# A change to a kernel

A Trainium2 kernel in raw Bass. Each change is traced through the code before it is run; then its result is given, and at the end why.

## The inputs

From the reference program:

~~~python
D_MODEL = 2048
BATCH = 1
SEQ = 256
DEPTH = 1
MIX_WIDTH = D_MODEL
DIFF_WIDTH = MIX_WIDTH // 2
MLA_WIDTH = MIX_WIDTH - DIFF_WIDTH
DH_DIFF = 64
DV_DIFF = 2 * DH_DIFF
H_DIFF = DIFF_WIDTH // DV_DIFF
QK_NOPE = 128
QK_ROPE = 64
QK_HEAD = QK_NOPE + QK_ROPE
V_MLA = 128
H_MLA = MLA_WIDTH // V_MLA
Q_LORA = 512
KV_LORA = 256
ROPE_THETA = 10000.0
D_FF = ((8 * D_MODEL + 3 * 256 - 1) // (3 * 256)) * 256
REL_BUCKETS = 32
REL_MAX_DIST = 128
Q_BLOCK = 128
EPS = 1e-6
Q_DIFF_COLS = H_DIFF * 2 * DH_DIFF
K_DIFF_COLS = H_DIFF * 2 * DH_DIFF
V_DIFF_COLS = H_DIFF * DV_DIFF
IN_COLS = Q_DIFF_COLS + K_DIFF_COLS + V_DIFF_COLS + Q_LORA + KV_LORA + QK_ROPE
N_MEM = 256
BRANCH_W = 1024
N_BRANCH = 3
CHUNK = 128
SG_GROUPS = 8
SG_GROUP_W = BRANCH_W // SG_GROUPS
SSM_GROUP_W = 16
SSM_GROUPS = BRANCH_W // SSM_GROUP_W
SSM_STATE = 64
XA_HEADS = 4
XA_HEAD_DIM = BRANCH_W // XA_HEADS
N_IN = 7 * BRANCH_W + N_BRANCH * D_MODEL
DT_MIN = 1e-3
DT_MAX = 1e-1
EIG_CLIP = 1e-4
def setup_inputs(seed=0):
    out = dict(first_inputs(seed))
    for name, value in second_inputs(seed + 1).items():
        if name != "x":
            out[name + "_2"] = value
    return out
def setup_inputs(seed=0):
    import zlib
    import numpy as np
    out = dict(_drawn_inputs(seed))
    spreads = {}
    factors = {'g_norm1': 8.0,
     'g_q_diff': 8.0,
     'g_k_diff': 8.0,
     'lambda_vecs': 8.0,
     'g_subln': 23.774,
     'g_q_a': 8.0,
     'g_kv_a': 8.0,
     'g_q_mla': 8.0,
     'g_k_mla': 8.0,
     'g_norm2': 7.068,
     'mem_norm_g_2': 41.711,
     'sg_ln_g_2': 42.456,
     'sg_ln_b_2': 64.0,
     'ssm_a_re_2': 64.0,
     'ssm_a_im_2': 26.352,
     'ssm_log_dt_2': 27.616,
     'ssm_b_re_2': 35.032,
     'ssm_b_im_2': 37.008,
     'ssm_c_re_2': 36.416,
     'ssm_c_im_2': 37.72,
     'glu_w_2': 27.0,
     'glu_b_2': 64.0,
     'pre_norm_g_2': 4.963,
     'post_norm_g_2': 8.0,
     'sg_w_2': 2.723,
     'sg_b_2': 8.0,
     'ssm_d_2': 8.0}
    for name, (base, spread) in spreads.items():
        noise = np.random.default_rng([zlib.crc32(name.encode()), seed]).standard_normal(out[name].shape)
        drawn = base * np.exp(spread * noise) if base else spread * noise
        out[name] = __import__('jax').numpy.asarray(drawn.astype(out[name].dtype))
    for name, factor in factors.items():
        out[name] = (out[name] * factor).astype(out[name].dtype)
    return out
~~~

## The kernel

This version passes the check below. Parts that the changes do not touch are left out, as marked.

~~~python
from contextlib import ExitStack, contextmanager
import numpy as np
import concourse.bass as bass
from concourse import mybir
F32 = mybir.dt.float32
F32R = mybir.dt.float32r
ALU = mybir.AluOpType
ACT = mybir.ActivationFunctionType
AXX = mybir.AxisListType.X
P = 128
SEQ = 256
TT = SEQ // P
# ... lines 13 to 16 left out
HD = 8
# ... lines 18 to 69 left out
class Place:
    SERIES = ("raw", "ring", "fold", "unit", "block", "chunk", "ada", "head", "norm", "tanh", "high", "link")
# ... lines 72 to 75 left out
    def at(self, series, ahead=0):
        v = self.n[series] + ahead
        return v if self.i is None or not self.per.get(series) else self.i * self.per[series] + v
    def step(self, series, k=1):
        self.n[series] += k
# ... lines 81 to 88 left out
    def link(self, ins):
        ins.then_inc(self.sem, 1)
        self.step("link")
        self.engine.wait_ge(self.sem, self.at("link"))
# ... lines 93 to 96 left out
        before = dict(self.n)
# ... lines 98 to 106 left out
def build(nc, t, out):
    ctx = ExitStack()
    with ctx:
        def sb(name, shape, dt=F32, stack=ctx):
            return stack.enter_context(nc.sbuf_tensor(name, shape, dt))
# ... lines 112 to 127 left out
        turned = sb("turned", [P, 2, W])
# ... lines 129 to 138 left out
        small = sb("small", [P, 2, 16])
# ... lines 140 to 151 left out
        with ExitStack() as ph:
# ... lines 153 to 161 left out
            rb_rows = sb("rb_rows", [32, HD], stack=ph)
# ... lines 163 to 167 left out
        with ExitStack() as ph:
# ... lines 169 to 173 left out
            stT = sb("stT", [P, 2, 2, W], stack=ph)
# ... lines 175 to 178 left out
            rtmp = sb("rtmp", [P, TT, HD, 32], stack=ph)
            q_pe = sb("q_pe", [P, TT, HD, 64], stack=ph)
# ... lines 181 to 184 left out
            bias_t = sb("bias_t", [P, HD, TT, SEQ], stack=ph)
        scaled_mla = lg[:, :, 1, 0:2 * P].rearrange("p s (a n) -> p s a n", a=TT)
# ... lines 187 to 235 left out
        psum = ctx.enter_context(nc.psum_tensor("psum", [P, 8, W], F32))
        line_dram = nc.dram_tensor("rel_line", (HD, P, W), F32, kind="Internal").ap()
# ... lines 238 to 242 left out
        pair_taken = [sem("pair0_taken"), sem("pair1_taken")]
        tile_full, tile_high = sem("tile_full"), sem("tile_high")
        tile_free = [sem("tile0_free"), sem("tile1_free")]
        chunks_turned, chunks_high, chunks_taken = sem("chunks_turned"), sem("chunks_high"), sem("chunks_taken")
# ... lines 247 to 249 left out
        act_link, dve_link, pool_link = sem("act_link"), sem("dve_link"), sem("pool_link")
# ... lines 251 to 259 left out
        head_staged, head_turned, head_taken, head_scored = (sem("head_" + n) for n in ("staged", "turned", "taken", "scored"))
        head_max, head_exp, head_mixed, head_wT, head_wT_taken = (sem("head_" + n) for n in ("max", "exp", "mixed", "wT", "wT_taken"))
        head_out, head_scaled, head_oT, head_high, head_done = (sem("head_" + n) for n in ("out", "scaled", "oT", "high", "done"))
# ... lines 263 to 282 left out
        block = ctx.enter_context(nc.Block())
        @block.sync
        def _(sp):
# ... lines 286 to 320 left out
            ahead = first_weights()
            load("bbbbgggg", ahead)
            load("b" * KD)
            for m in range(3):
                load(B2, ahead)
            load(G8 + G8, ahead)
            for b in range(1, 7):
                load(B7, ahead)
            load("gbgbgg", ahead)
# ... lines 330 to 334 left out
            for b in range(4):
                if b == 0:
                    src = walk("w_out", 0, 0, W)
                    load(S0, src)
                    sp.wait_ge(head_done, 2 + 16)
# ... lines 340 to 380 left out
        def _(pe):
# ... lines 382 to 385 left out
            pe.sem_inc(pair_taken[0], 1)
            pe.sem_inc(pair_taken[1], 1)
            pe.sem_inc(chunks_taken, 2)
            pe.sem_inc(ada_taken, 1)
            pe.sem_inc(head_done, 2)
            pe.sem_inc(tanh_used, 1)
            def turn(srcs, rows=P):
                bank = 4 + pl.slot("chunk", 2)
                pe.wait_ge(chunks_taken, pl.at("chunk", 1))
# ... lines 395 to 398 left out
                pl.step("chunk")
# ... lines 400 to 402 left out
            def operand_ready():
                pe.wait_ge(chunks_taken, pl.at("chunk", 2))
            def banks_free():
                operand_ready()
                pe.wait_ge(pair_taken[0], (pl.n["block"] + 1) // 2 + 1)
                pe.wait_ge(pair_taken[1], pl.n["block"] // 2 + 1)
# ... lines 409 to 411 left out
            def multiply(seg):
                for kind in seg:
# ... lines 414 to 419 left out
                    if u == 0:
                        pe.wait_ge(pair_taken[b], pl.at("block", 0) // 2 + 1 if pl.i is None else taken_value(b))
# ... lines 422 to 438 left out
            def sum_ada():
# ... lines 440 to 442 left out
                elif g in RING_AGAIN:
# ... lines 444 to 456 left out
            def turn_and_multiply(x, kinds, ready=None):
                before = pl.n["chunk"]
                operand_ready()
                pe.wait_ge(ada_taken, pl.at("ada", 1))
                def turn_chunk(u):
                    if u >= 4:
                        pe.wait_ge(chunks_taken, 2 + before + u - 3)
# ... lines 464 to 470 left out
                    pl.step("chunk")
# ... lines 472 to 474 left out
                for u in range(8):
                    pe.wait_ge(chunks_taken, 2 + before + u + 1)
# ... lines 477 to 493 left out
            for m in range(3):
# ... lines 495 to 497 left out
                if m == 1:
                    pe.wait_ge(steps_set, 1)
                    bank = 4 + pl.slot("chunk", 2)
                    pe.wait_ge(chunks_taken, pl.at("chunk", 1))
# ... lines 502 to 504 left out
                    pl.step("chunk")
            begin(x_hi, x_lo, 0, 8)
            multiply(G8)
            pe.wait_ge(pair_taken[0], 2 + 1)
# ... lines 509 to 526 left out
            def turn_weights(s, wgt, done, h):
                pe.wait_ge(done, h)
                for kt in range(2):
                    for i in range(TT):
                        last = pe.transpose(psum[:, 4 * s, kt * SEQ + i * P:kt * SEQ + (i + 1) * P],
                                            wgt[:, i * SEQ + kt * P:i * SEQ + (kt + 1) * P], ident[:, :])
                last.then_inc(head_wT, 1)
            def weigh(s, wT, value, h, bank):
                pe.wait_ge(head_wT_taken, h)
                pe.wait_ge(head_done, h)
                for i in range(TT):
                    for kt in range(2):
                        last = pe.matmul(psum[:, bank, i * P:(i + 1) * P], wT[:, kt * SEQ + i * P:kt * SEQ + (i + 1) * P],
                                         value(kt), start=(kt == 0), stop=(kt == 1))
                last.then_inc(head_out, 1)
            def turn_out(s, scaled, h, bank):
                pe.wait_ge(head_scaled, h)
# ... lines 544 to 563 stand in the diff
                        for a in range(TT):
# ... lines 565 to 589 stand in the diff
            for b in range(4):
                begin(c_hi, c_lo, 4, 1)
# ... lines 592 to 598 stand in the diff
                        pe.transpose(psum[:, 4 * s, j * P:(j + 1) * P], staged[:, s, j, :], ident[:, :])
                    for j in range(4):
# ... lines 601 to 635 stand in the diff
                multiply(D_LATE[4 if b == 0 else 0:] if b in (0, 2) else D_EVEN)
                if b % 2:
                    sum_ada()
            def turn_hidden(n):
                pe.wait_ge(hidden_set, n)
                turn_all(hid, 4)
            def ffn_body(seg, n=None, last=False):
                begin(x_hi, x_lo, 0, 8)
                multiply(seg)
                multiply(seg)
                if n is not None:
                    turn_hidden(n)
                if last:
                    sum_ada()
# ... lines 650 to 656 left out
            with pl.loop("ffn", 2, raw=16, unit=16, block=2, chunk=2) as i:
# ... lines 658 to 669 left out
            with pl.loop("ffn2", 4, raw=16, unit=16, block=2, chunk=2) as i:
# ... lines 671 to 677 left out
            def turned_tile(name, srcs):
                to = tile(name)
                for j, src in enumerate(srcs):
                    last = pe.transpose(to[:, j * P:(j + 1) * P], src, ident[:, :])
# ... lines 682 to 684 left out
            def up_to(u):
                while pl.n["unit"] - first < u:
# ... lines 687 to 690 left out
                    elif at >= F_END:
                        if (at - F_END) % 8 == 0:
                            begin(m_hi, m_lo, 0, 8)
                    elif at < XG_END:
                        if at % 8 == 0:
                            begin(x_hi, x_lo, 0, 8)
                    elif BR2_END <= at < GLU_END:
                        if at % 4 == 0:
                            begin(yb_hi, yb_lo, 0, 4)
                    else:
# ... lines 701 to 703 left out
                        elif c == 8:
# ... lines 705 to 717 left out
            def read(k):
                pe.wait_ge(states_set, k + 1)
                to = tile(f"read{k}")
                for f in range(2):
                    for ri in range(2):
                        for q in range(4):
                            rows = slice(32 * q, 32 * q + 32)
                            last = pe.matmul(to[rows, f * SEQ:(f + 1) * SEQ], cT[:, ri, 2 * k + f, rows],
                                             states[:, :, ri, 4 * f + q, :], start=(ri == 0), stop=(ri == 1), skip_group_check=True)
                last.then_inc(tile_full, 1)
            def gate_z(k):
                to = tile(f"z{k}")
                for g in (2 * k, 2 * k + 1):
                    last = pe.matmul(to[:, g % 2 * 256:g % 2 * 256 + 256], sgT[:, g, :], y_x[:, :, g * P:(g + 1) * P],
# ... lines 732 to 736 left out
            def score(h):
                pe.wait_ge(q_turned, h + 1)
                to = tile(f"s{h}")
                for a in range(TT):
                    for j in range(2):
                        last = pe.matmul(to[:, a * SEQ:(a + 1) * SEQ], q_T[:, h % 2, j * SEQ + a * P:j * SEQ + (a + 1) * P],
# ... lines 743 to 747 left out
            def weigh_x(h):
                pe.wait_ge(x_wT_set, h + 1)
                to = tile(f"o{h}")
                for i in range(TT):
                    for kt in range(2):
                        last = pe.matmul(to[:, i * 256:(i + 1) * 256], x_wT[:, h % 2, kt * SEQ + i * P:kt * SEQ + (i + 1) * P],
# ... lines 754 to 771 left out
            pe.wait_ge(chunks_taken, pl.at("chunk", 1))
# ... lines 773 to 903 left out
        def _(act):
# ... lines 905 to 912 left out
            def split(seg, width=W):
                for kind in seg:
                    if kind == "g":
# ... lines 916 to 918 left out
                        act.activation(w_hi[:, s, :, 0:width], raw[:, r, :, 0:width], ACT.Copy).then_inc(hi_ready, 1)
                        pl.step("unit")
                    pl.step("raw")
            def high(hi, scales=None, shifts=None, bank=None):
                c = pl.slot("chunk", 2)
                act.wait_ge(chunks_turned, pl.at("chunk", 1))
                if bank is None:
                    bank = 4 + c
                else:
                    act.wait_ge(chunks_taken, pl.at("chunk", 1))
                if scales is None:
                    src = psum[:, bank, :]
                else:
                    for k in range(2):
                        last = act.activation(turned[:, c, k * SEQ:(k + 1) * SEQ], psum[:, bank, k * SEQ:(k + 1) * SEQ],
                                              ACT.Identity, scale=scales[k], bias=shifts[k] if shifts else 0.0)
                    pl.link(last)
                    src = turned[:, c, :]
                act.activation(hi, src.rearrange("p (k t) -> p k t", t=SEQ), ACT.Copy).then_inc(chunks_high, 1)
                pl.step("chunk")
# ... lines 939 to 945 left out
            def skip_chunks(n):
                pl.step("chunk", n)
            def all_multiplied():
                act.wait_ge(units_multiplied, pl.at("unit", SLOTS))
            def copy_out(dst, beyond, width=W):
                p = pl.slot("block", 2)
                act.wait_ge(units_multiplied, pl.at("unit", SLOTS - beyond))
                act.activation(dst, pair(p)[:, :, 0:width], ACT.Copy).then_inc(pair_taken[p], 1)
# ... lines 954 to 970 left out
            act.wait_ge(chunks_taken, 2 + 1)
# ... lines 972 to 976 left out
            for a in range(TT):
                act.activation(m_tok[:, a, :], m_tok[:, a, :], ACT.Copy, scale=stats[:, 0, a:a + 1]).then_inc(mem_scaled, 1)
# ... lines 979 to 983 left out
            act.wait_ge(chunks_taken, 2 + 2)
# ... lines 985 to 990 left out
            for a in range(TT):
                act.activation(x_tok[:, a, :], x_tok[:, a, :], ACT.Copy, scale=stats[:, 1, a:a + 1]).then_inc(x_scaled, 1)
# ... lines 993 to 1009 left out
            act.wait_ge(chunks_taken, pl.at("chunk", 2))
            def cols_of(b):
                return proj[:, :, b * W:b * W + in_width(b)]
            def evicted():
                act.wait_ge(pair_taken[0], taken_count(0))
                act.wait_ge(pair_taken[1], taken_count(1))
# ... lines 1016 to 1048 left out
            def take_weights(s, dst, h):
                act.wait_ge(head_wT, h)
                act.activation(dst, psum[:, 4 * s, :], ACT.Copy).then_inc(head_wT_taken, 1)
            def begin_diff(ahead):
                for s in range(2):
                    act.wait_ge(head_turned, pl.at("head", ahead + s + 1))
                    act.activation(stT[:, s, 0, 0:SEQ], psum[:, 4 * s, 0:SEQ], ACT.Identity, scale=col("g_q_diff"))
                    act.activation(stT[:, s, 0, SEQ:2 * SEQ], psum[:, 4 * s, SEQ:2 * SEQ], ACT.Identity,
                                   scale=col("g_k_diff")).then_inc(head_taken, 1)
            def weights_diff(ahead):
                for s in range(2):
                    act.wait_ge(head_max, pl.at("head", ahead + s + 1))
                    for c in range(2):
                        for a in range(TT):
                            e = lg[:, s, c, a * SEQ:(a + 1) * SEQ]
# ... lines 1064 to 1070 stand in the diff
                    act.wait_ge(head_out, pl.at("head", s + 1))
                    for a in range(TT):
# ... lines 1073 to 1093 stand in the diff
            for b in range(1, 3):
                split(C_Q[b])
                copy_out(proj[:, :, (b - 1) * W:b * W], 2)
            split("ga")
            copy_out(proj[:, :, 2 * W:3 * W], 1)
            evicted()
            for a in range(TT):
                act.activation(squares[:, a, 0:1536], qm[:, a, :], ACT.Square).then_inc(latent_squared, 1)
            pl.step("norm")
            for b in range(1, 4):
                split("ga")
                copy_out(proj[:, :, (b + 2) * W:(b + 3) * W], 1)
            copy_out(proj[:, :, 6 * W:7 * W], 0)
            evicted()
            for a in range(TT):
                act.activation(lg[:, a, :, :].rearrange("p c (h n) -> p (c h) n", n=P),
                               kvm[:, a, :].rearrange("p (h n) -> p h n", n=256)[:, :, 0:P], ACT.Square).then_inc(latent_squared, 1)
            pl.step("norm")
            def begin_mla(ahead):
                for s in range(2):
# ... lines 1114 to 1120 stand in the diff
                    for a in range(TT):
# ... lines 1122 to 1145 stand in the diff
                for a in range(TT):
                    last = act.activation(to[a], x1[:, a, b * W:(b + 1) * W], ACT.Square, accum_out=part_sums[:, a, b:b + 1])
                pl.link(last)
                act.sem_inc(x1_squared, 1)
            spare = [x1_spare[:, a, :] for a in range(TT)]
            for b in range(4):
                seg = D_LATE if b in (0, 2) else D_EVEN
                split("g" * (seg[:8].count("g") - (4 if b == 0 else 0)))
                if b:
                    square_block(b - 1, b, spare)
                split("g" * seg[8:].count("g"))
            pl.step("block", 4)
            square_block(3, 4, spare)
            pl.step("norm")
# ... lines 1160 to 1164 left out
            def ffn_body(seg, at=None):
                split(seg + seg + S0)
                if at is not None:
                    high_hidden(at)
                    act.wait_ge(chunks_turned, pl.at("chunk", 0))
# ... lines 1170 to 1178 left out
            with pl.loop("ffn", 2, raw=16, unit=16, block=2, chunk=2, tanh=1) as i:
# ... lines 1180 to 1187 left out
            with pl.loop("ffn2", 4, raw=16, unit=16, block=2, chunk=2, tanh=1) as i:
# ... lines 1189 to 1194 left out
            def take(name, dst):
                n = TILE[name]
                act.wait_ge(tile_full, n + 1)
                act.activation(dst, psum[:, 4 + n % 2, :].rearrange("p (k t) -> p k t", t=dst.shape[2]), ACT.Copy).then_inc(
                    tile_free[n % 2], 1)
            def take_high(name, k, hi=yo_hi):
                n = TILE[f"{name}{k}"]
                act.wait_ge(tile_full, n + 1)
                act.activation(hi[:, 2 * k:2 * k + 2, :], psum[:, 4 + n % 2, :].rearrange("p (k t) -> p k t", t=SEQ),
                               ACT.Copy).then_inc(tile_high, 1)
            th = acc[:, :, :]
            def copy_to(dst, ready, b):
# ... lines 1207 to 1210 left out
                last.then_inc(pair_taken[p], 1)
                pl.step("block")
                act.wait_ge(pair_taken[p], taken_count(p))
# ... lines 1214 to 1225 left out
            def branch_gate():
# ... lines 1227 to 1229 left out
                act.sem_inc(pair_taken[p], 1)
                pl.step("block", 2)
            def take_q(h):
                n = TILE[f"q{h}"]
                act.wait_ge(tile_full, n + 1)
                act.activation(q_T[:, h % 2, :], psum[:, 4 + n % 2, :], ACT.Copy).then_inc(tile_free[n % 2], 1)
                act.wait_ge(tile_free[n % 2], n // 2 + 1)
                act.sem_inc(q_turned, 1)
            def exp_x(h):
                n, s = TILE[f"s{h}"], h % 2
                act.wait_ge(x_max, h + 1)
                for a in range(TT):
                    last = act.activation(x_w[:, s, a * SEQ:(a + 1) * SEQ], psum[:, 4 + n % 2, a * SEQ:(a + 1) * SEQ], ACT.Exp,
                                          bias=small[:, s, a:a + 1], scale=SC_X, accum_out=small[:, s, 4 + a:5 + a])
# ... lines 1244 to 1246 left out
            def take_x_weights(h):
                n = TILE[f"w{h}"]
                act.wait_ge(tile_full, n + 1)
                act.activation(x_wT[:, h % 2, :], psum[:, 4 + n % 2, :], ACT.Copy).then_inc(x_wT_set, 1)
# ... lines 1251 to 1373 left out
            for k in range(4):
                act.activation(yb_hi[:, 2 * k:2 * k + 2, :], uT[:, 2 * k:2 * k + 2, :], ACT.Copy, scale=0.5).then_inc(yb_high, 1)
# ... lines 1376 to 1410 left out
        def _(dve):
            pl = Place(dve, "dve", dve_link)
            link = pl.link
            def work(seg, width=W):
                for kind in seg:
# ... lines 1416 to 1422 left out
                    else:
                        g, k = pl.n["fold"] // KD, pl.n["fold"] % KD
                        to, c = sums_of(g), c_act[:, 2, k:k + 1]
# ... lines 1426 to 1436 left out
                        if k:
                            last = dve.scalar_tensor_tensor(to, src, c, to, ALU.mult, ALU.add)
                        else:
                            if before > 0:
                                dve.wait_ge(ada_summed, before)
                            last = dve.tensor_scalar(to, src, c, None, ALU.mult)
# ... lines 1443 to 1458 left out
            def low(hi, lo, from_turned=False, bank=None):
                c = pl.slot("chunk", 2)
                src = turned[:, c, :] if from_turned else psum[:, 4 + c, :]
                dve.wait_ge(chunks_high, pl.at("high", 1))
                dve.tensor_tensor(lo, src.rearrange("p (k t) -> p k t", t=SEQ), hi.bitcast(F32), ALU.subtract).then_inc(chunks_taken, 1)
                pl.step("chunk")
# ... lines 1465 to 1472 left out
            def plain(copies):
                c = pl.slot("chunk", 2)
                dve.wait_ge(chunks_turned, pl.at("chunk", 1))
                for dst, lo, n in copies:
                    last = dve.tensor_copy(dst, psum[:, 4 + c, lo:lo + n])
                last.then_inc(chunks_taken, 1)
                pl.step("chunk")
            plain([(col("c", 0, KD), 0, KD)])
            dve.wait_ge(c_tanh, 1)
            dve.wait_ge(chunks_taken, pl.at("chunk", 2))
# ... lines 1483 to 1486 left out
            dve.wait_ge(chunks_taken, pl.at("chunk", 2))
# ... lines 1488 to 1524 left out
            link(dve.reciprocal(row(11), row(10)))
# ... lines 1526 to 1534 left out
            link(dve.reciprocal(row(22), row(19)))
# ... lines 1536 to 1545 left out
            c = pl.slot("chunk", 2)
            dve.wait_ge(chunks_turned, pl.at("chunk", 1))
            dve.tensor_copy(ssm_cols[:, :, :].rearrange("p k j -> p (k j)"), psum[:, 4 + c, 0:160]).then_inc(chunks_taken, 1)
            dve.sem_inc(ssm_cols_set, 1)
            pl.step("chunk")
# ... lines 1551 to 1575 left out
                seg, width = B7 if n < 7 else B6, in_width(IN_ORDER[n])
                work(seg[:8], width)
                if n == 3:
                    scale_latent()
                if n == 4:
                    low_all(c_hi[:, 0:4, :], c_lo[:, 0:4, :], 4, True)
                if n in (4, 6):
                    take_ada(2 + n // 2)
                if n == 7:
                    sum_heads(0)
                    sum_heads(1)
                work(seg[8:], width)
                if n == 4:
                    low_all(c_hi[:, 4:6, :], c_lo[:, 4:6, :], 2, True)
# ... lines 1590 to 1595 stand in the diff
                    by = qk_scale[:, :, 16 * n + 2 * h:16 * n + 2 * h + 2].unsqueeze(3).to_broadcast([P, TT, 2, 64])
                    last = dve.tensor_tensor(staged[:, s, 2 * n:2 * n + 2, :].rearrange("p a (c d) -> p a c d", c=2), src, by, ALU.mult)
                last.then_inc(head_staged, 1)
            def take_out(s, h, from_turned, dst, src):
                dve.wait_ge(head_high, h)
                dve.tensor_tensor(dst, src.unsqueeze(1), from_turned, ALU.subtract).then_inc(head_done, 1)
            def scores_diff(i, ahead):
                for s in range(2):
# ... lines 1604 to 1609 stand in the diff
                                      negate=True).then_inc(head_max, 1)
            def mix_diff(ahead):
                for s in range(2):
                    dve.wait_ge(head_exp, pl.at("head", ahead + s + 1))
                    link(dve.reciprocal(small[:, s, 8:12], small[:, s, 4:8]))
                    link(dve.tensor_scalar(small[:, s, 10:12], small[:, s, 10:12], lam[:, 5:6], None, ALU.mult))
                    for a in range(TT):
                        e = lg[:, s, 0, a * SEQ:(a + 1) * SEQ]
                        last = dve.tensor_scalar(e, e, small[:, s, 8 + a:9 + a], None, ALU.mult)
                    link(last)
                    for a in range(TT):
                        e = lg[:, s, 0, a * SEQ:(a + 1) * SEQ]
                        last = dve.scalar_tensor_tensor(e, lg[:, s, 1, a * SEQ:(a + 1) * SEQ], small[:, s, 10 + a:11 + a], e,
                                                        ALU.mult, ALU.add)
                    last.then_inc(head_mixed, 1)
            def scale_diff():
                for s in range(2):
                    dve.wait_ge(norm_given, pl.at("norm", s + 1))
                    for a in range(TT):
                        last = dve.tensor_scalar(staged[:, s, 4 + a, :], psum[:, 4 * s + 3, a * P:(a + 1) * P],
                                                 stats[:, 5 + s, a:a + 1], None, ALU.mult)
                    last.then_inc(head_scaled, 1)
            def end_diff(i):
                for s in range(2):
                    h = slice(i * 2 + s, i * 2 + s + 1)
                    take_out(s, pl.at("head", s + 1), x_hi[:, h, :].bitcast(F32), x_lo[:, h, :], turned[:, s, 0:SEQ])
                pl.step("norm", 2)
            dve.wait_ge(norm_given, pl.at("norm", 1))
            pl.step("norm")
# ... lines 1639 to 1656 stand in the diff
            end_diff(HD // 2 - 1)
            pl.step("head", 2)
            work(C_Q[1] + C_Q[2] + "ga")
            dve.wait_ge(pe_in, 32)
            for a in range(TT):
                dve.wait_ge(latent_squared, a + 1)
                last = dve.tensor_reduce(head_stats[:, a * HD:(a + 1) * HD], squares[:, a, 0:1536].rearrange("p (h n) -> p h n", n=192), AXX, ALU.add)
            last.then_inc(norm_asked, 1)
            work("ga")
            q4 = qm.rearrange("p a (h n) -> p a h n", n=192)[:, :, :, P:192]
            gain_q = pe_gain[:, 0:1, :].unsqueeze(1).to_broadcast([P, TT, HD, 64])
            dve.tensor_tensor(q4, q4, gain_q, ALU.mult)
            link(dve.tensor_tensor(k_pe[:, :, :], kpe, kpe, ALU.mult))
            work("ga")
# ... lines 1671 to 1682 left out
            wide = [rope[:, n, :, :].unsqueeze(2).to_broadcast([P, TT, HD, 32]) for n in range(2)]
# ... lines 1684 to 1688 left out
            for a in range(TT):
                dve.wait_ge(latent_squared, 3 + a)
                last = dve.tensor_reduce(head_stats[:, 16 + a * HD:16 + (a + 1) * HD], lg[:, a, :, :].rearrange("p c (h n) -> p (c h) n", n=P),
                                         AXX, ALU.add)
            link(last)
            for a in range(TT):
                k = head_stats[:, 16 + a * HD:16 + (a + 1) * HD]
                last = dve.tensor_scalar(k, k, head_stats[:, 32 + a:33 + a], None, ALU.add)
            last.then_inc(norm_asked, 1)
            dve.wait_ge(norm_given, pl.at("norm", 2))
            pl.step("norm", 2)
            q_by = head_stats[:, 0:16].rearrange("p (a h) -> p a h", a=TT)
            k_by = head_stats[:, 16:32].rearrange("p (a h) -> p a h", a=TT)
            def finish_scores(h, s, scale):
                dve.wait_ge(head_scored, h)
                link(dve.tensor_reduce(small[:, s, 0:2], psum[:, 4 * s + 2, :].rearrange("p (a k) -> p a k", a=TT), AXX, ALU.max,
                                       negate=True))
                dve.tensor_scalar(small[:, s, 0:2], small[:, s, 0:2], scale, None, ALU.mult).then_inc(head_max, 1)
# ... lines 1707 to 1712 stand in the diff
                    dve.tensor_tensor(staged[:, s, 4, :].rearrange("p (a n) -> p a n", a=TT),
                                      q_pe[:, :, h:h + 1, :].rearrange("p a h n -> p a (h n)"),
                                      hq.to_broadcast([P, TT, 64]), ALU.mult)
                    dve.tensor_tensor(staged[:, s, 5, :].rearrange("p (a n) -> p a n", a=TT), k_pe[:, :, :],
                                      hk.to_broadcast([P, TT, 64]), ALU.mult).then_inc(head_staged, 1)
            def max_mla(ahead):
                for s in range(2):
                    finish_scores(pl.at("head", ahead + s + 1), s, SC_MLA)
# ... lines 1721 to 1732 stand in the diff
                for s in range(2):
# ... lines 1734 to 1747 stand in the diff
            work("gg")
            end_mla(HD // 2 - 1)
            pl.step("head", 2)
            def add_gated(b, beyond, signal=True):
                p = pl.slot("block", 2)
                cut = slice(b * W, (b + 1) * W)
                dve.wait_ge(units_multiplied, pl.at("unit", SLOTS - beyond))
                gate = gate_row[:, cut].unsqueeze(1).to_broadcast([P, TT, W])
                dve.tensor_tensor(xn[:, :, cut], pair(p), gate, ALU.mult).then_inc(pair_taken[p], 1)
                pl.step("block")
                dve.wait_ge(pair_taken[p], (pl.n["block"] + 1 - p) // 2 + 1)
                link(dve.tensor_tensor(x1[:, :, cut], x1[:, :, cut], xn[:, :, cut], ALU.add))
                if signal:
                    dve.sem_inc(x1_block, 1)
# ... lines 1762 to 1789 left out
            def gate_hidden():
                p = pl.slot("block", 2)
                dve.wait_ge(tanh_ready, pl.at("tanh", 1))
                dve.scalar_tensor_tensor(hid[:, :, :], hid[:, :, :], 1.0, pair(p), ALU.add, ALU.mult).then_inc(pair_taken[p], 1)
                pl.step("block")
            def up_hidden(beyond):
                p = pl.slot("block", 2)
                dve.wait_ge(units_multiplied, pl.at("unit", SLOTS - beyond))
                dve.wait_ge(pair_taken[1 - p], taken_now(1 - p))
                dve.scalar_tensor_tensor(hid[:, :, :], hid[:, :, :], 0.5, pair(p), ALU.mult, ALU.mult).then_inc(pair_taken[p], 1)
                pl.step("block")
                pl.step("tanh")
                dve.wait_ge(pair_taken[p], taken_now(p))
# ... lines 1803 to 1824 left out
            with pl.loop("ffn", 2, raw=16, unit=16, block=2, chunk=2, high=2, tanh=1) as i:
# ... lines 1826 to 1840 left out
            with pl.loop("ffn2", 4, raw=16, unit=16, block=2, chunk=2, high=2, tanh=1) as i:
# ... lines 1842 to 1846 left out
            def gate_into(dst, b, by=0.5):
# ... lines 1848 to 1857 left out
                dve.sem_inc(pair_taken[p], 1)
# ... lines 1859 to 1868 left out
            def temp(r):
                return turned[:, r, :].rearrange("p (j b t) -> p j b t", j=2, t=TAU)
# ... lines 1871 to 1934 left out
            def max_x(h):
                n, s = TILE[f"s{h}"], h % 2
                dve.wait_ge(tile_full, n + 1)
                link(dve.tensor_reduce(small[:, s, 0:2], psum[:, 4 + n % 2, :].rearrange("p (a k) -> p a k", a=TT), AXX, ALU.max,
                                       negate=True))
                dve.tensor_scalar(small[:, s, 0:2], small[:, s, 0:2], SC_X, None, ALU.mult).then_inc(x_max, 1)
            def take_x(h):
                n, s = TILE[f"o{h}"], h % 2
                dve.wait_ge(x_exp, h + 1)
                link(dve.reciprocal(small[:, s, 8:10], small[:, s, 4:6]))
                dve.wait_ge(tile_full, n + 1)
                for a in range(TT):
                    last = dve.tensor_scalar(y_x[:, a, h * 256:(h + 1) * 256], psum[:, 4 + n % 2, a * 256:(a + 1) * 256],
                                             small[:, s, 8 + a:9 + a], None, ALU.mult)
# ... lines 1949 to 1956 left out
            def merge(c, first_branch=False):
# ... lines 1958 to 1961 left out
                dve.sem_inc(pair_taken[1 - g], 1)
# ... lines 1963 to 2206 left out
            for b in range(2):
# ... lines 2208 to 2213 left out
                dve.sem_inc(pair_taken[p], 1)
# ... lines 2215 to 2243 left out
            for b in range(4):
# ... lines 2245 to 2249 left out
                if b < 3:
                    last.then_inc(pair_taken[p], 1)
# ... lines 2252 to 2263 left out
        def _(pool):
# ... lines 2265 to 2295 left out
            pool.tensor_copy(rb_wide[:, :].rearrange("p (h j) -> p h j", h=HD),
                             rb_rows[:, :].unsqueeze(2).to_broadcast([32, HD, P // HD])).then_inc(heads_spread, 1)
# ... lines 2298 to 2301 left out
            pool.dma_start(line_dram.rearrange("h (j r) n -> (h j) r n", r=HD),
                           rb_line[:, :].unsqueeze(1).to_broadcast([P, HD, W])).then_inc(line_out, 16)
            pool.wait_ge(line_out, 16)
            pool.wait_ge(chunks_taken, 2 + 2 + 8 + 1 + 4 + 8)
# ... lines 2306 to 2310 left out
            for a in range(TT):
                pool.dma_start(bias_t[:, :, a, :],
                               bass.AP(line_dram.tensor, SEQ - 1 - a * P, [[W - 1, P], [P * W, HD], [1, SEQ]])).then_inc(bias_in, 16)
            inverse_root(None, 64, 64)
            with pl.loop("diff", HD // 2, norm=2) as i:
# ... lines 2316 to 2323 left out
            pool.wait_ge(head_done, 2 + 16)
# ... lines 2325 to 2414 left out
def kernel(**inputs):
# ... lines 2416 to 2420 left out
    for name, value in inputs.items():
# ... lines 2422 to 2424 left out
        elif name == "w_branch_2":
            a = a.reshape(-1, D)
        elif name != "rel_bias":
# ... lines 2428 to 2439 left out
~~~

## The check

Each version is built for the chip and then run in the instruction-level simulator with its race detector on. The run must end, and the outputs must be finite and agree with the reference within bounds. A version can fail by a data race, a semaphore race, a deadlock, NaN or inf, wrong values, a read of memory that it has not written, or a refusal by the build. The simulator fills memory that was never written with NaN and refuses most reads of bytes that still belong to an earlier tile.

## Change 1, to the kernel above

~~~diff
--- before.py
+++ after.py
@@ -544,20 +544,18 @@
                 for i in range(TT):
                     last = pe.transpose(psum[:, bank, 256 + i * P:256 + (i + 1) * P], scaled[:, i, :], ident[:, :])
                 last.then_inc(head_oT, 1)
-            def begin_diff(ahead):
-                if not ahead:
-                    pe.wait_ge(pair_taken[0], (pl.n["block"] + 1) // 2 + 1)
-                    pe.wait_ge(chunks_taken, pl.at("chunk", 2))
+            def turn_diff(ahead):
                 for s in range(2):
                     pe.wait_ge(head_staged, pl.at("head", ahead + s + 1))
                     for j in range(4):
                         last = pe.transpose(psum[:, 4 * s, j * P:(j + 1) * P], staged[:, s, j, :], ident[:, :])
                     last.then_inc(head_turned, 1)
-                if not ahead:
-                    pe.wait_ge(pair_taken[1], pl.n["block"] // 2 + 1)
+            def score_diff(ahead):
                 for s in range(2):
                     pe.wait_ge(head_taken, pl.at("head", ahead + s + 1))
-                    if s == 1 and not ahead:
+                    if ahead:
+                        pe.wait_ge(head_max, pl.at("head", ahead + s - 1))
+                    elif s == 1:
                         pe.wait_ge(ada_taken, pl.at("ada", 1))
                     for c in range(2):
                         half = slice(64 * c, 64 * c + 64)
@@ -565,25 +563,37 @@
                             last = pe.matmul(psum[:, 4 * s + 1 + c, a * SEQ:(a + 1) * SEQ], stT[half, s, 0, a * P:(a + 1) * P],
                                              stT[half, s, 0, SEQ:2 * SEQ], start=True, stop=True)
                     last.then_inc(head_scored, 1)
-            def end_diff(i, then):
+            def weigh_diff(i):
                 for s in range(2):
                     turn_weights(s, lg[:, s, 0, :], head_mixed, pl.at("head", s + 1))
                 for s in range(2):
                     weigh(s, stT[:, s, 1, :], lambda kt: proj[:, kt, i * 256 + 2048 + s * P:i * 256 + 2048 + (s + 1) * P],
                           pl.at("head", s + 1), 4 * s + 3)
-                then()
+            def turn_out_diff():
                 for s in range(2):
                     turn_out(s, staged[:, s, 4:6, :], pl.at("head", s + 1), 4 * s + 3)
-                pl.step("head", 2)
             def first_latent():
                 begin(c_hi, c_lo, 0, 2)
                 multiply(C_Q[0])
             multiply(A4)
-            begin_diff(0)
-            for i in range(HD // 2 - 1):
-                end_diff(i, lambda: begin_diff(2))
-            end_diff(HD // 2 - 1, first_latent)
-            pe.wait_ge(head_done, pl.at("head", 2))
+            pe.wait_ge(pair_taken[0], (pl.n["block"] + 1) // 2 + 1)
+            pe.wait_ge(chunks_taken, pl.at("chunk", 2))
+            turn_diff(0)
+            pe.wait_ge(pair_taken[1], pl.n["block"] // 2 + 1)
+            score_diff(0)
+            turn_diff(2)
+            score_diff(2)
+            for i in range(HD // 2):
+                weigh_diff(i)
+                if i < HD // 2 - 2:
+                    turn_diff(4)
+                elif i == HD // 2 - 1:
+                    first_latent()
+                turn_out_diff()
+                if i < HD // 2 - 2:
+                    score_diff(4)
+                pl.step("head", 2)
+            pe.wait_ge(head_done, pl.at("head", 0))
             for b in range(1, 3):
                 begin(c_hi, c_lo, 0, 2)
                 multiply(C_Q[b])
@@ -592,7 +602,7 @@
                 multiply("ga")
             sum_ada()
             banks_free()
-            def begin_mla(ahead):
+            def turn_mla(ahead):
                 for s in range(2):
                     pe.wait_ge(head_staged, pl.at("head", ahead + s + 1))
                     for j in range(4):
@@ -601,35 +611,46 @@
                         last = pe.transpose(psum[0:64, 4 * s + 3, j * P:(j + 1) * P],
                                             staged[:, s, 4 + j // 2, (j % 2) * 64:(j % 2) * 64 + 64], ident[:, :])
                     last.then_inc(head_turned, 1)
+            def score_mla(ahead):
                 for s in range(2):
                     pe.wait_ge(head_taken, pl.at("head", ahead + s + 1))
-                    if s == 1 and not ahead:
+                    if ahead:
+                        pe.wait_ge(head_exp, pl.at("head", ahead + s - 1))
+                    elif s == 1:
                         pe.wait_ge(ada_taken, pl.at("ada", 1))
                     for a in range(TT):
                         to = psum[:, 4 * s + 2, a * SEQ:(a + 1) * SEQ]
                         pe.matmul(to, stT[:, s, 0, a * P:(a + 1) * P], stT[:, s, 0, SEQ:2 * SEQ], start=True, stop=False)
-                        last = pe.matmul(to, stT[0:64, s, 1, a * P:(a + 1) * P], stT[0:64, s, 1, SEQ:2 * SEQ],
-                                         start=False, stop=True)
+                        last = pe.matmul(to, turned[0:64, s, a * P:(a + 1) * P], turned[0:64, s, SEQ:2 * SEQ], start=False, stop=True)
                     last.then_inc(head_scored, 1)
-            def end_mla(i, then):
+            def weigh_mla(i):
                 for s in range(2):
                     turn_weights(s, lg[:, s, 0, :], head_exp, pl.at("head", s + 1))
                 for s in range(2):
                     weigh(s, stT[:, s, 1, :], lambda kt: kvm[:, kt, i * 512 + s * 256 + P:i * 512 + (s + 1) * 256],
                           pl.at("head", s + 1), 4 * s + 1)
-                then()
+            def turn_out_mla():
                 for s in range(2):
                     turn_out(s, scaled_mla[:, s, :, :], pl.at("head", s + 1), 4 * s + 1)
-                pl.step("head", 2)
             def first_out():
                 pe.wait_ge(head_exp, pl.at("head", 2))
                 begin(x_hi, x_lo, 0, 8)
                 multiply(S0)
-            begin_mla(0)
-            for i in range(HD // 2 - 1):
-                end_mla(i, lambda: begin_mla(2))
-            end_mla(HD // 2 - 1, first_out)
-            pe.wait_ge(head_done, pl.at("head", 2))
+            turn_mla(0)
+            score_mla(0)
+            turn_mla(2)
+            score_mla(2)
+            for i in range(HD // 2):
+                weigh_mla(i)
+                if i < HD // 2 - 2:
+                    turn_mla(4)
+                elif i == HD // 2 - 1:
+                    first_out()
+                turn_out_mla()
+                if i < HD // 2 - 2:
+                    score_mla(4)
+                pl.step("head", 2)
+            pe.wait_ge(head_done, pl.at("head", 0))
             for b in range(4):
                 if b:
                     begin(x_hi, x_lo, 0, 8)
@@ -1064,7 +1085,7 @@
                             k = 2 * c + a
                             last = act.activation(e, e, ACT.Exp, bias=small[:, s, k:k + 1], accum_out=small[:, s, 4 + k:5 + k])
                     last.then_inc(head_exp, 1)
-            def end_diff(i, then):
+            def square_out():
                 for s in range(2):
                     take_weights(s, stT[:, s, 1, :], pl.at("head", s + 1))
                 for s in range(2):
@@ -1073,21 +1094,26 @@
                         last = act.activation(staged[:, s, 4 + a, :], psum[:, 4 * s + 3, a * P:(a + 1) * P], ACT.Square,
                                               scale=P ** -0.5, accum_out=stats[:, 5 + s, a:a + 1])
                     last.then_inc(norm_asked, 1)
-                then()
+            def high_diff(i):
                 for s in range(2):
                     act.wait_ge(head_oT, pl.at("head", s + 1))
                     pl.link(act.activation(turned[:, s, 0:SEQ], psum[:, 4 * s + 3, 256:512], ACT.Identity, scale=comb[:, 2, 0:1]))
                     act.activation(x_hi[:, i * 2 + s:i * 2 + s + 1, :], turned[:, s, 0:SEQ].unsqueeze(1), ACT.Copy).then_inc(head_high, 1)
             split(A4)
             begin_diff(0)
+            begin_diff(2)
             weights_diff(0)
             for i in range(HD // 2 - 1):
-                end_diff(i, lambda: begin_diff(2))
+                square_out()
                 weights_diff(2)
+                high_diff(i)
+                if i < HD // 2 - 2:
+                    begin_diff(4)
                 pl.step("head", 2)
                 pl.step("norm", 2)
             split(C_Q[0])
-            end_diff(HD // 2 - 1, lambda: None)
+            square_out()
+            high_diff(HD // 2 - 1)
             pl.step("head", 2)
             pl.step("norm", 2)
             act.wait_ge(head_done, pl.at("head", 2))
@@ -1114,7 +1140,7 @@
                     act.wait_ge(head_turned, pl.at("head", ahead + s + 1))
                     act.activation(stT[:, s, 0, 0:SEQ], psum[:, 4 * s, 0:SEQ], ACT.Identity, scale=col("g_q_mla"))
                     act.activation(stT[:, s, 0, SEQ:2 * SEQ], psum[:, 4 * s, SEQ:2 * SEQ], ACT.Identity, scale=col("g_k_mla"))
-                    act.activation(stT[0:64, s, 1, :], psum[0:64, 4 * s + 3, :], ACT.Copy).then_inc(head_taken, 1)
+                    act.activation(turned[0:64, s, :], psum[0:64, 4 * s + 3, :], ACT.Copy).then_inc(head_taken, 1)
             def weights_mla(ahead):
                 for s in range(2):
                     act.wait_ge(head_max, pl.at("head", ahead + s + 1))
@@ -1122,24 +1148,27 @@
                         last = act.activation(lg[:, s, 0, a * SEQ:(a + 1) * SEQ], psum[:, 4 * s + 2, a * SEQ:(a + 1) * SEQ], ACT.Exp,
                                               bias=small[:, s, a:a + 1], scale=SC_MLA, accum_out=small[:, s, 4 + a:5 + a])
                     last.then_inc(head_exp, 1)
-            def end_mla(i, then):
+            def take_weights_mla():
                 for s in range(2):
                     take_weights(s, stT[:, s, 1, :], pl.at("head", s + 1))
-                for s in range(2):
-                    act.wait_ge(head_out, pl.at("head", s + 1))
-                then()
+            def high_mla(i):
                 for s in range(2):
                     act.wait_ge(head_oT, pl.at("head", s + 1))
                     act.activation(x_hi[:, i * 2 + 8 + s:i * 2 + 9 + s, :], psum[:, 4 * s + 1, 256:512].unsqueeze(1),
                                    ACT.Copy).then_inc(head_high, 1)
             begin_mla(0)
+            begin_mla(2)
             weights_mla(0)
             for i in range(HD // 2 - 1):
-                end_mla(i, lambda: begin_mla(2))
+                take_weights_mla()
                 weights_mla(2)
+                high_mla(i)
+                if i < HD // 2 - 2:
+                    begin_mla(4)
                 pl.step("head", 2)
             split(S0)
-            end_mla(HD // 2 - 1, lambda: None)
+            take_weights_mla()
+            high_mla(HD // 2 - 1)
             pl.step("head", 2)
             def square_block(b, done, to):
                 act.wait_ge(x1_block, done)
@@ -1590,6 +1619,8 @@
             pl.step("block", 8)
             qk_scale = head_stats[:, :].rearrange("p (a g) -> p a g", a=TT)
             def stage_diff(i, s, ahead=0):
+                if i + ahead:
+                    dve.wait_ge(head_turned, 2 * (i + ahead - 1) + s + 1)
                 for n in range(2):
                     h = 2 * (i + ahead) + s
                     src = proj[:, :, 1024 * n + P * h:1024 * n + P * (h + 1)].rearrange("p a (c d) -> p a c d", c=2)
@@ -1604,6 +1635,8 @@
                     dve.wait_ge(head_scored, pl.at("head", ahead + s + 1))
                     b = 4 * s + 1
                     h = i * 2 + ahead + s
+                    if h >= 2:
+                        dve.wait_ge(head_wT, h - 1)
                     bias = bias_t[:, h:h + 1, :, :].rearrange("p h a k -> p h (a k)").to_broadcast([P, 2, W])
                     link(dve.scalar_tensor_tensor(lg[:, s, :, :], psum[:, b:b + 2, :], SC_DIFF, bias, ALU.mult, ALU.add))
                     dve.tensor_reduce(small[:, s, 0:4], lg[:, s, :, :].rearrange("p c (a k) -> p (c a) k", a=TT), AXX, ALU.max,
@@ -1639,18 +1672,21 @@
             for s in range(2):
                 stage_diff(0, s)
             take_ada(6)
+            for s in range(2):
+                stage_diff(0, s, 1)
             dve.wait_ge(bias_in, 16 * TT)
             scores_diff(0, 0)
             work("a")
             mix_diff(0)
             for i in range(HD // 2 - 1):
-                for s in range(2):
-                    stage_diff(i, s, 1)
+                if i < HD // 2 - 2:
+                    for s in range(2):
+                        stage_diff(i, s, 2)
+                scores_diff(i, 2)
                 scale_diff()
-                scores_diff(i, 2)
-                end_diff(i)
                 work("a")
                 mix_diff(2)
+                end_diff(i)
                 pl.step("head", 2)
             work(C_Q[0])
             scale_diff()
@@ -1707,6 +1743,8 @@
             def stage_mla(i, ahead):
                 for s in range(2):
                     h = i * 2 + ahead + s
+                    if h >= 2:
+                        dve.wait_ge(head_turned, HD + h - 1)
                     hq, hk = q_by[:, :, h:h + 1], k_by[:, :, h:h + 1]
                     dve.tensor_tensor(staged[:, s, 0:2, :], qm[:, :, 192 * h:192 * h + P], hq.to_broadcast([P, TT, P]), ALU.mult)
                     dve.tensor_tensor(staged[:, s, 2:4, :], kvm[:, :, 256 * h:256 * h + P], hk.to_broadcast([P, TT, P]), ALU.mult)
@@ -1721,12 +1759,14 @@
             def sums_mla(ahead):
                 for s in range(2):
                     dve.wait_ge(head_exp, pl.at("head", ahead + s + 1))
-                    link(dve.reciprocal(small[:, s, 8:10], small[:, s, 4:6]))
+                    k = 8 + (pl.n["head"] + ahead) // 2 % 2 * 2
+                    link(dve.reciprocal(small[:, s, k:k + 2], small[:, s, 4:6]))
             def scale_mla():
+                k = 8 + pl.n["head"] // 2 % 2 * 2
                 for s in range(2):
                     dve.wait_ge(head_out, pl.at("head", s + 1))
                     for a in range(TT):
-                        last = dve.tensor_scalar(scaled_mla[:, s, a, :], psum[:, 4 * s + 1, a * P:(a + 1) * P], small[:, s, 8 + a:9 + a],
+                        last = dve.tensor_scalar(scaled_mla[:, s, a, :], psum[:, 4 * s + 1, a * P:(a + 1) * P], small[:, s, k + a:k + a + 1],
                                                  None, ALU.mult)
                     last.then_inc(head_scaled, 1)
             def end_mla(i):
@@ -1734,14 +1774,16 @@
                     h = slice(i * 2 + 8 + s, i * 2 + 9 + s)
                     take_out(s, pl.at("head", s + 1), x_hi[:, h, :].bitcast(F32), x_lo[:, h, :], psum[:, 4 * s + 1, 256:512])
             stage_mla(0, 0)
+            stage_mla(0, 2)
             max_mla(0)
             sums_mla(0)
             for i in range(HD // 2 - 1):
-                stage_mla(i, 2)
+                if i < HD // 2 - 2:
+                    stage_mla(i, 4)
+                max_mla(2)
                 scale_mla()
-                max_mla(2)
+                sums_mla(2)
                 end_mla(i)
-                sums_mla(2)
                 pl.step("head", 2)
             work("gg")
             scale_mla()
~~~

### Trace

**Step 1. Inventory, in diff order.**
- PE diff: `begin_diff`/`end_diff` become `turn_diff`, `score_diff`, `weigh_diff`, `turn_out_diff`. Pair 1 is turned and scored before pair 0 is weighed. Banks 4s, 4s+1, 4s+2, 4s+3; new wait on `head_max`; the closing wait goes from `at("head", 2)` to `at("head", 0)`.
- PE mla: same split, new wait on `head_exp`; the rope operand moves from `stT[0:64, s, 1, ...]` to `turned[0:64, s, ...]`; same closing change.
- ACT: `begin_diff(2)` is hoisted, then `square_out`, `weights_diff(2)`, `high_diff`, `begin_diff(4)`. Mla is alike, with the copy into `turned` and the `head_out` wait dropped.
- DVE: `stage_*` gains `head_turned` waits, `scores_diff` gains `head_wT`, `mix_diff`/`sums_mla` move ahead of `end_*`, `small` columns alternate 8/10.

**Step 2. Diff start-up: can it block?** DVE stages pair 0, runs `take_ada(6)`, then stages pair 1 after `head_turned` ≥ 2*(0+1-1)+s+1 = 1, 2. PE supplies these in `turn_diff(0)`. PE `score_diff(0)` needs `head_taken` 1, 2 from ACT `begin_diff(0)`. `turn_diff(2)` needs `head_staged` 3, 4, already reachable. ACT `begin_diff(2)` needs `head_turned` 3, 4. PE `score_diff(2)` needs `head_taken` 3, 4 and `head_max` 0+2+s-1 = 1, 2; DVE `scores_diff(0, 0)` needs only `head_scored` 1, 2. No cycle.

**Step 3. Does pair 1 overwrite pair 0 early?**
- Bank 4s: `turn_diff(2)` follows both `head_taken` waits of `score_diff(0)`.
- `stT[:, s, 0]`: ACT rewrites it after `head_turned` 3+s, raised by transposes issued after `score_diff(0)`. The Trainium skill's tensor-engine page says matmuls start and end in program order, so those reads are done.
- Banks 4s+1, 4s+2: the `head_max` increment follows the linked `scalar_tensor_tensor` that read them.
- `staged[:, s, 0:4]`: guarded by the `head_turned` wait.

**Step 4. First loop trip, i=0.** PE `weigh_diff(0)` needs `head_mixed` 1, 2, `head_wT_taken` 1, 2, `head_done` 1, 2 (initial 2). DVE issues stage pair 2 (`head_turned` 3, 4 present), then `scores_diff(0, 2)`: h=2+s, `head_wT` ≥ h-1 = 1, 2, so `lg[:, s]` is rewritten after its transpose. Then `scale_diff`. ACT: `square_out` (head_wT, then head_out 1, 2), `weights_diff(2)` (head_max 3, 4), `high_diff(0)` (head_oT 1, 2).

PE next does `turn_diff(4)` into bank 4s, whose wT was taken; `turn_out_diff` needs `head_scaled`, which DVE reaches after scores that wait on already issued work; then `score_diff(4)` needs `head_taken` 5, 6, which ACT gives after `high_diff(0)`, whose `head_oT` PE raised earlier. `head_max` 3+s is met. DVE `mix_diff(2)` needs head_exp 3, 4, given before `high_diff(0)`; `end_diff(0)` raises `head_done` to 4. No cycle.

**Step 5. Middle and last trips.** i=1, head=2: PE waits `head_done` 3, 4; `turn_diff(4)` waits `head_staged` 7, 8, which DVE gives at i=1 (h=6+s). At i=2 nobody stages, turns or begins: all three guards are `i < HD // 2 - 2`. `scores_diff(2, 2)` takes h=6+s with `head_scored` 7, 8 from PE at i=1. At i=3 `first_latent` sits between weighing and turning, as before.

Could `square_out` of pair i+1 hit `staged[:, s, 4:6]` or `stats` while pair i still uses them? It waits on `head_out`, from PE matmuls issued after pair i's `turn_out`, itself behind `head_scaled`. Ordered. `turned[:, s, 0:SEQ]` is rewritten after `head_oT` of pair i+1, behind PE's `head_done` wait for pair i.

**Step 6. The closing wait of diff.** The old value was 8+2 = 10: two initial plus eight heads. The new one is 8, already met when `weigh_diff(3)` waited 7, 8. So PE no longer waits for the last pair itself. Can `multiply(C_Q[1])` write bank 3 (if the pair there is banks 2, 3) while ACT or DVE still reads s=0's output?

ACT's `split(C_Q[b])` for b=1 comes after its kept `act.wait_ge(head_done, pl.at("head", 2))`, with head=8: ten. DVE's `work(C_Q[1] + ...)` comes after `end_diff(HD // 2 - 1)`. Any C_Q[1] unit PE multiplies is made by these, so its first matmul lies behind head_done=10, provided `multiply` waits for its unit. Those lines are left out; but weights cannot be multiplied correctly unless it does. The explicit wait is then redundant.

**Step 7. Mla start-up and `turned`.** Who else holds `turned`? Diff's `high_diff` wrote it and `take_out` read it; ACT has passed head_done ≥ 10 before `begin_mla(0)`. Printed lines between show no `high` call. `turned` is `[P, 2, W]` F32; the copy is 64 partitions by 512, matching the bank, and the matmul reads rows 0:64 on both operands, same dtype as `stT`. `head_taken` is on this copy, the last of three, so PE's read follows the write.

ACT's `begin_mla(2)` rewrites `turned` after `head_turned` 11, 12, issued after `score_mla(0)` on PE. Bank 4s+3 rewritten by `turn_mla(2)` follows `head_taken` 9, 10.

**Step 8. Mla loop values.** `stage_mla(0, 2)`: h=2+s waits HD+h-1 = 9, 10. `stage_mla(0, 4)`: 11, 12. `score_mla(2)` waits `head_exp` 8+2+s-1 = 9, 10, so bank 4s+2 has been read. `weights_mla(2)` overwrites `lg[:, s, 0]` after `take_weights` saw `head_wT` 9, 10. It overwrites `small[:, s, 4:6]` after `head_max` 11, 12, issued behind DVE's linked reciprocal of pair 0.

Reciprocal columns: head=8 gives k=8 for sums(0) and scale; sums(2) gives 10//2%2=1, k=10; scale at head=10 reads 10. Last: sums at head=12 ahead 2 writes 10, scale at 14 reads 10. `small` has 16 columns.

The dropped ACT `head_out` wait: it protected `stT[:, s, 1]` from the rope copy, now elsewhere. `take_weights` of pair i+1 waits `head_wT`, behind pair i's `weigh` on PE.

Order: PE weigh(0), turn(4), turn_out, score(4); ACT take, weights(2), high, begin(4); DVE stage(4), max(2), scale, sums(2), end. Each wait points to an item already issued elsewhere.

**Step 9. Closing wait of mla.** The old value was 18, the new 16. x_hi/x_lo tiles 14, 15 come from the last pair. Can `multiply(D_LATE[4:])` read them early? SP waits `head_done, 2 + 16` right after `load(S0, src)`, so units loaded after it are behind 18. DVE's `end_mla(HD // 2 - 1)` also precedes its later work, and the fourth S0 unit would cover only the earlier tiles. Which raws follow is left out, but the printed order gates them.

**Step 10. Weighing.** Nothing traced leaves a hazard or a cycle. The riskiest accesses are PE's products after the loosened `at("head", 0)` waits; they are closed by ACT's kept wait for ten, by SP's wait for eighteen and by DVE's program order, with the unit waits inside `multiply` unseen. Next is `turned` as rope buffer, closed by `head_turned` after `score_mla`. The forecast is that the version will pass.

Verdict before the run: it passes the check (chance of passing: 80 in 100).

### Result

The version passed the check.

## Why change 1 passed

A near version failed with a data race:

~~~text
RaceCondition: Single-core race (core 0)
WRITE(small) without proper synchronization with prior op READ(small) which is DVE instruction #477, but this WRITE is only synchronized with DVE instructions through #475.
Prior Instruction I-15931 : DVE TensorScalarPtr wait:S[head_out]>=9 out=[dt.float32@lg_set+512:[[2048, 128], [1, 128]]] in=[dt.float32@psum_set+512:[[4096, 128], [1, 128]], dt.float32@small_set+8:[[32, 128], [1, 1]]] op0=AluOpType.mult reverse0=False op1=AluOpType.bypass reverse1=False apply_transpose=False is_tensor_scalar_addr=False is_scalar_tensor_tensor=False is_tensor_tensor_scan=False negate_second_output=False 
[cut]
~~~

From that version to this one:

~~~diff
--- before.py
+++ after.py
@@ -1760,10 +1760,12 @@
                 for s in range(2):
                     dve.wait_ge(head_exp, pl.at("head", ahead + s + 1))
-                    link(dve.reciprocal(small[:, s, 8:10], small[:, s, 4:6]))
+                    k = 8 + (pl.n["head"] + ahead) // 2 % 2 * 2
+                    link(dve.reciprocal(small[:, s, k:k + 2], small[:, s, 4:6]))
             def scale_mla():
+                k = 8 + pl.n["head"] // 2 % 2 * 2
                 for s in range(2):
                     dve.wait_ge(head_out, pl.at("head", s + 1))
                     for a in range(TT):
-                        last = dve.tensor_scalar(scaled_mla[:, s, a, :], psum[:, 4 * s + 1, a * P:(a + 1) * P], small[:, s, 8 + a:9 + a],
+                        last = dve.tensor_scalar(scaled_mla[:, s, a, :], psum[:, 4 * s + 1, a * P:(a + 1) * P], small[:, s, k + a:k + a + 1],
                                                  None, ALU.mult)
                     last.then_inc(head_scaled, 1)
~~~

The weakest place is the order of DVE's mla trip. Before the change, `end_mla(i)` stood ahead of `sums_mla(2)`, and its `dve.wait_ge(head_high, h)` followed `head_scaled`, PE's `turn_out` and ACT, so the reads in `scale_mla` were over before the reciprocal rewrote columns 8:10. The change puts `sums_mla(2)` straight after `scale_mla`, and `head_exp` says nothing about those reads.

The near version kept `small[:, s, 8:10]`. Its message names the read: instruction #477, `head_out` >= 9, `small_set+8`, which is pair 0, s = 0, a = 0. The unsynchronised WRITE is cut off; it is likely the reciprocal of `sums_mla(2)`.

The differing line `k = 8 + (pl.n["head"] + ahead) // 2 % 2 * 2` removes the clash. At head 8 the scale reads from column 8 while the next sums write from 10. At head 10 the sums write from 8 again, but by then the first trip's `end_mla` has waited for `head_high`, which closes the old reads.

The deciding rule is the message's: program order on DVE does not order a write after an earlier DVE read. The Bass rules say same-engine waits are often required; the Trainium skill measures only read-after-write. What the near version would do on a chip is not run.

The trace in hindsight. The forecast was right. Step 8 decided it in part: its column values recount correctly (8, 10, 8, 10 over the four pairs). It did not ask why the columns alternate: the unordered DVE read then write, and the `head_high` wait that makes reuse two pairs later safe, are not mentioned. Step 10 ranked the loosened closing waits and `turned` as riskiest instead. Steps 6 and 9 rested on left-out lines of `multiply` and of the loads, and "the fourth S0 unit would cover only the earlier tiles" was a guess. In the simulator the pass settles both doubts: the closing waits of 8 and 16 raise no race.

To carry over. When a reorder removes a semaphore wait between a DVE read and a later DVE write of the same columns, check that write-after-read as if it crossed engines. With alternating slots, also find the wait that ends the old reads before the slot returns.
